# A change to a kernel

A Trainium2 kernel in raw Bass for eight cores. Each change is traced through the code before it is run; then its result is given, and at the end why.

## The inputs

From the reference program:

~~~python
D_MODEL = 1024
BATCH = 8
SEQ = 2048
DEPTH = 2
DEC_BATCH = 128
DEC_SEQ = 1
PAST_LEN = 16384
PAGE_SIZE = 128
N_MIXERS = 2
N_LAYERS_A = (DEPTH + 1) // 2
N_LAYERS_B = DEPTH // 2
D_FF = 2816
CONV_A_WIDTH = 31
CONV_B_WIDTH = 3
RMS_EPS = 1e-6
LN_EPS = 1e-5
FFN_RES_WEIGHT = 0.5
kernel_name = "hybrid_conformer_shortconv_decoder_step"
def setup_inputs(seed: int = 0) -> dict:
    key = jax.random.key(seed)
    ks = iter(jax.random.split(key, 32))
    f32 = jnp.float32
    D = D_MODEL
    def nrm(shape, scale):
        return jax.random.normal(next(ks), shape, f32) * scale
    def gain(shape):
        return 1.0 + 0.02 * jax.random.normal(next(ks), shape, f32)
    return {
        "x_prompt": nrm((BATCH, SEQ, D), 1.0),
        "x_sample": nrm((DEC_BATCH, DEC_SEQ, D), 1.0),
        "state_conv_a": nrm((N_LAYERS_A, DEC_BATCH, CONV_A_WIDTH - 1, D), 1.0),
        "state_conv_b": nrm((N_LAYERS_B, DEC_BATCH, CONV_B_WIDTH - 1, D), 1.0),
        "ffn1_norm": gain((DEPTH, D)),
        "ffn1_w_gate": nrm((DEPTH, D, D_FF), D ** -0.5),
        "ffn1_w_up": nrm((DEPTH, D, D_FF), D ** -0.5),
        "ffn1_w_down": nrm((DEPTH, D_FF, D), D_FF ** -0.5),
        "mix_norm": gain((DEPTH, D)),
        "ffn2_norm": gain((DEPTH, D)),
        "ffn2_w_gate": nrm((DEPTH, D, D_FF), D ** -0.5),
        "ffn2_w_up": nrm((DEPTH, D, D_FF), D ** -0.5),
        "ffn2_w_down": nrm((DEPTH, D_FF, D), D_FF ** -0.5),
        "final_norm": gain((D,)),
        "a_w_pw1": nrm((N_LAYERS_A, D, 2 * D), D ** -0.5),
        "a_b_pw1": nrm((N_LAYERS_A, 2 * D), 0.02),
        "a_w_dw": nrm((N_LAYERS_A, CONV_A_WIDTH, D), CONV_A_WIDTH ** -0.5),
        "a_b_dw": nrm((N_LAYERS_A, D), 0.02),
        "a_ln_g": gain((N_LAYERS_A, D)),
        "a_ln_b": nrm((N_LAYERS_A, D), 0.02),
        "a_w_pw2": nrm((N_LAYERS_A, D, D), D ** -0.5),
        "a_b_pw2": nrm((N_LAYERS_A, D), 0.02),
        "b_w_in": nrm((N_LAYERS_B, D, 3 * D), D ** -0.5),
        "b_w_conv": nrm((N_LAYERS_B, CONV_B_WIDTH, D), CONV_B_WIDTH ** -0.5),
        "b_w_out": nrm((N_LAYERS_B, D, D), D ** -0.5),
    }
~~~

## The kernel

This version passes the check below. Parts that the changes do not touch are left out, as marked.

~~~python
import collections
import contextlib
import numpy as np
import concourse.bass as bass
import concourse.mybir as mybir
from concourse.bass_utils import run_bass_kernel_spmd
F32 = mybir.dt.float32
BF16 = mybir.dt.bfloat16
U8 = mybir.dt.uint8
I16 = mybir.dt.int16
U32 = mybir.dt.uint32
AF = mybir.ActivationFunctionType
ALU = mybir.AluOpType
AX = mybir.AxisListType
NCORES = 8
D = 1024
DFF = 2816
SEQ = 2048
NSAMP = 16
TT = SEQ + NSAMP
KC = 8
CA_W = 31
CB_W = 3
TILES = [(0, 412), (412, 412), (824, 412), (1236, 412), (1648, 416)]
NT = len(TILES)
LASTP = SEQ - TILES[-1][0]
PW2_NEEDS = [(0,), (1,), (2,), (3,), (3, 4)]
CONV_TILES = [(0, 512), (512, 512), (1024, 512), (1536, 512), (2048, 16)]
FFN_GROUPS = [(0, 6), (6, 8), (14, 8)]
RMS_EPS = 1e-6
LN_EPS = 1e-5
C_FFN1N = (0, 8)
C_MIXN = (16, 24)
C_FFN2N = (32, 40)
C_FINN = 48
C_BPW1 = 56
C_BDW = 72
C_LNG = 80
C_LNB = 88
C_BPW2 = 96
C_WDW = 104
C_WCB = 352
C_ID32 = 376
C_EPS_RMS = 408
C_EPS_LN = 409
NCONST = 416
PH = 4
PW = SEQ // PH
JTAPS = [9, 9, 8, 8]
JOFF = [0, 9, 18, 26]
NTAP = 34
VPAD = 8
VW = VPAD + PW
NG = D // 32
DG_SLOTS = 3
NSLOT = 6
SLOT_ELEMS = 2048
HB_W = 2080
O_X = 0
O_XN = O_X + KC * TT * 4
O_HB = O_XN + KC * TT * 2
O_WR = O_HB + KC * HB_W * 2
O_CONST = O_WR + NSLOT * SLOT_ELEMS * 2
O_WQP = O_CONST + NCONST * 4
O_MASK = O_WQP + NG * NTAP * 4
O_ONES = O_MASK + 64
O_ST = O_ONES + 256
O_RS = O_ST + 4096
O_SQ = O_RS + 4096
O_S = O_SQ + 8192
O_CB = O_S
O_DG = O_CB + 16384
O_SM = O_DG + DG_SLOTS * 4 * 9 * 32 * 2
O_VLAST = O_SM
O_VS = O_VLAST + 1024
O_SA = O_VS + 512
O_SO = O_SA + 3840
O_TS = O_SO + 1920
O_CSB = O_TS + 128
O_QS = O_CSB + 512
O_U = O_S
O_T = O_U + 16384
O_SB = O_T + 8192
O_ACCB = max(O_SB + 4096, O_QS + 512)
ARENA = O_ACCB + 1024
class Prog:
    ENGS = ("pe", "act", "dve", "pool", "sp")
    def __init__(self):
        self.ops = {e: [] for e in self.ENGS}
        self.cnt = {}
        self.waited = {e: {} for e in self.ENGS}
    def tick(self, sem, amount):
        self.cnt[sem] = self.cnt.get(sem, 0) + amount
        return (sem, self.cnt[sem])
    def wait(self, eng, tk):
        if tk is None:
            return
        sem, val = tk
        if self.waited[eng].get(sem, 0) >= val:
            return
        self.waited[eng][sem] = val
        self.ops[eng].append(("wait", sem, val))
    def emit(self, eng, fn, waits=(), sem="auto", amount=1):
        for w in waits:
            self.wait(eng, w)
        if sem == "auto":
            sem = "p_" + eng
        tk = None
        if sem is not None:
            tk = self.tick(sem, amount)
        self.ops[eng].append(("op", fn, (sem, amount) if sem is not None else None))
        return tk
def build_program(stop_after=6):
    nc = bass.Bass("TRN2", target_bir_lowering=False)
    P = Prog()
    def din(name, shape):
        return nc.dram_tensor(name, list(shape), F32, kind="ExternalInput").ap()
    def dout(name, shape):
        return nc.dram_tensor(name, list(shape), F32, kind="ExternalOutput").ap()
# ... lines 120 to 139 left out
    vb = nc.dram_tensor("vb", [D, SEQ], BF16, kind="Internal").ap()
    es = contextlib.ExitStack()
    arena = es.enter_context(nc.sbuf_tensor("arena", [128, ARENA], U8))
    psum = es.enter_context(nc.psum_tensor("ps", [128, 8, 512], F32))
    def view(off, shape, dt):
        isz = 4 if dt in (F32, U32) else 2
        n = int(np.prod(shape))
        v = arena[:, off:off + n * isz].bitcast(dt)
        if len(shape) == 1:
            return v
        if len(shape) == 2:
            return v.rearrange("p (a b) -> p a b", a=shape[0])
        if len(shape) == 3:
            return v.rearrange("p (a b c) -> p a b c", a=shape[0], b=shape[1])
        raise ValueError
    X = view(O_X, [KC, TT], F32)
    XN = view(O_XN, [KC, TT], BF16)
    HB = view(O_HB, [KC, HB_W], BF16)
    WR = view(O_WR, [NSLOT, SLOT_ELEMS], BF16)
    CONST = view(O_CONST, [NCONST], F32)
    ONES = view(O_ONES, [128], BF16)
    ST = view(O_ST, [2, 512], F32)
    RS = view(O_RS, [2, 512], F32)
    SQ = view(O_SQ, [KC, 512], BF16)
    SQF = view(O_SQ, [4, 512], F32)
    SQA = view(O_HB + 4 * HB_W * 2, [7, 512], F32)
    ACCB0 = view(O_HB + 4 * HB_W * 2 + 14336, [512], BF16)
    ACCB = view(O_ACCB, [512], BF16)
    CB = view(O_CB, [KC, 512], F32)
    WQP = view(O_WQP, [NG, NTAP], U32)
    WQP16 = view(O_WQP, [NG * NTAP, 2], BF16)
    WQF = view(O_DG, [NG * NTAP], F32)
    MASK32 = view(O_MASK, [16], U32)
    MASK16 = view(O_MASK, [32], I16)
    DGW = view(O_DG, [DG_SLOTS * 4, 9, 32], BF16)
    DGW32 = view(O_DG, [DG_SLOTS * 4, 9, 16], U32)
    V4 = view(O_HB, [NG, VW], BF16)
    VST = view(O_CB, [4, SEQ], BF16)
    VLAST = view(O_VLAST, [KC, 8, PH], F32)
    VS = view(O_VS, [KC, NSAMP], F32)
    SA = view(O_SA, [2, NSAMP, 30], F32)
    SO = view(O_SO, [NSAMP, 30], F32)
    CSB = view(O_CSB, [KC, NSAMP], F32)
    CBB_S = view(O_QS, [KC, NSAMP], BF16)
    CQ_S = view(O_QS + 256, [KC, NSAMP], BF16)
    UR = view(O_U, [2, SEQ], F32)
    TR_A = view(O_T, [SEQ], F32)
    US = view(O_SB, [KC, NSAMP], F32)
    TSS = view(O_SB + 512, [KC, NSAMP], F32)
    UBL = view(O_SB + 1024, [KC, 2], F32)
    SBO = view(O_SB + 1088, [KC, NSAMP * 2], F32)
    SBI = view(O_SB + 2112, [KC, NSAMP * 2], F32)
    TAS = view(O_SB + 3136, [NSAMP], F32)
    TBS = view(O_SB + 3200, [NSAMP], F32)
    C4 = view(O_SQ, [2, 512], F32)
    CBB = XN[:, 0:4, 1536:2048]
    CQ = XN[:, 4:8, 1536:2048]
    MV = view(O_SQ + 4096, [2, 512], F32)
    def ccol(c0, n=1):
        return CONST[:, c0:c0 + n]
    class Banks:
        def __init__(self):
            self.free = [[] for _ in range(8)]
            self.rr = 0
            self.srr = 0
            self.nrot = 6
        def get(self, n):
            out = []
            for _ in range(n):
                out.append(self.rr)
                self.rr = (self.rr + 1) % self.nrot
            return out
        def stat(self):
            b = 6 + self.srr
            self.srr ^= 1
            return b
        def wait_free(self, b):
            for tk in self.free[b]:
                P.wait("pe", tk)
            self.free[b] = []
        def release(self, b, *tks):
            self.free[b] = [t for t in tks if t is not None]
    PS = Banks()
    def slot_view(slot, shape):
        n = int(np.prod(shape))
        return WR[:, slot, 0:n].rearrange("p (a b) -> p a b", a=shape[0])
    class WRing:
        def __init__(self):
            self.units = []
            self.next_dma = 0
            self.free_slots = [(i, None) for i in range(NSLOT)]
            self.slot_of = {}
            self.load_tk = {}
            self.cursor = 0
            self.half_tk = {}
        def plan(self, src, shape, tag):
            self.units.append((src, shape, tag))
        def topup(self, limit=None):
            while self.next_dma < (limit or len(self.units)) and self.free_slots:
                v = self.next_dma
                slot, ftk = self.free_slots.pop(0)
                src, shape, _ = self.units[v]
                dst = slot_view(slot, shape)
                tk = P.emit("pool", (lambda e, dst=dst, src=src: e.dma_start(out=dst, in_=src)),
                            waits=[ftk], sem="w%d" % slot, amount=16)
                self.load_tk[v] = tk
                self.slot_of[v] = slot
                self.next_dma += 1
        def first_pair(self, gate):
            for half in range(2):
                for v in range(2):
                    src, shape, _ = self.units[v]
                    dst = slot_view(v, shape)
                    c0 = half * 128
                    tk = P.emit("pool", (lambda e, dst=dst, src=src, c0=c0: e.dma_start(
                        out=dst[:, :, c0:c0 + 128], in_=src[:, :, c0:c0 + 128])),
                        waits=[gate], sem=("w%d" if half else "wh%d") % v, amount=16)
                    if half:
                        self.load_tk[v] = tk
                        self.slot_of[v] = v
                    else:
                        self.half_tk[v] = tk
            self.free_slots = self.free_slots[2:]
            self.next_dma = 2
        def acquire(self, tag):
            u = self.cursor
            assert self.units[u][2] == tag, (self.units[u][2], tag)
            self.cursor += 1
            self.topup()
            assert u in self.load_tk, "weight ring exhausted (too many units held)"
            return u, slot_view(self.slot_of[u], self.units[u][1]), self.load_tk[u]
        def release(self, u, tk):
            self.free_slots.append((self.slot_of[u], tk))
            self.topup()
    W = WRing()
    ld_x = {}
    X_PIECES = [4, 2, 2, 1, 1]
    def colblock(wmat, c0, width=256):
        return wmat[:, c0:c0 + width].rearrange("(k p) f -> p k f", p=128)
    def rowblock(wmat, r0, nrows_chunks, c0, width=256):
        return wmat[r0 * 128:(r0 + nrows_chunks) * 128, c0:c0 + width].rearrange("(r p) f -> p r f", p=128)
    def plan_ffn(name, wg, wu, wd):
        for (j0, n) in FFN_GROUPS:
            for jp in range(0, n, 2):
                W.plan(colblock(wg, (j0 + jp) * 128), [KC, 256], name + "g%d" % (j0 + jp))
                W.plan(colblock(wu, (j0 + jp) * 128), [KC, 256], name + "u%d" % (j0 + jp))
            for mp in range(4):
                W.plan(rowblock(wd, j0, n, mp * 256), [n, 256], name + "d%d_%d" % (j0, mp))
    phases = ["ffn1_0", "mixA", "ffn2_0", "ffn1_1", "mixB", "ffn2_1", "final"]
    if stop_after >= 0:
        plan_ffn("f10", w_f1g[0], w_f1u[0], w_f1d[0])
# ... lines 291 to 310 left out
    x_w = {}
    xn_tk = [[None] * KC for _ in range(NT)]
    st_free = [None, None]
    st_rr = [0]
# ... lines 315 to 317 left out
    acc_free = [None]
    accb_free = {}
    out_tks = []
    def st_next():
        s = st_rr[0]
        st_rr[0] ^= 1
        return s
    xsrc = xT.rearrange("(c p) t -> p c t", p=128)
    def load_x(ti, eng):
        t0, w = TILES[ti]
        n = KC // X_PIECES[ti]
        for j in range(X_PIECES[ti]):
            x_tk[ti] = ld_x[ti, j] = P.emit(eng, (lambda e, t0=t0, w=w, c0=j * n, c1=(j + 1) * n: e.dma_start(
                out=X[:, c0:c1, t0:t0 + w], in_=xsrc[:, c0:c1, t0:t0 + w])), sem="ld_x%d_%d" % (ti, j), amount=16)
    load_x(0, "sp")
    c_tk = P.emit("sp", lambda e: e.dma_start(out=CONST, in_=consts), sem="ld_c", amount=16)
    for ti in range(1, NT):
        if ti == 1:
            W.first_pair(ld_x[0, 0])
        elif ti < 4:
            W.topup(limit=2 * ti)
        load_x(ti, "pool")
    def x_ld(ti, c):
        return ld_x[ti, c * X_PIECES[ti] // KC]
    wq_tk = P.emit("sp", lambda e: e.dma_start(out=WQF, in_=wq), waits=[x_tk[4]], sem="ld_wq", amount=16)
    ones_tk = P.emit("dve", lambda e: e.memset(ONES, 1.0))
    P.wait("pe", ones_tk)
    def warm_up(n):
        if n == 0:
            return
        (b,) = PS.get(1)
        PS.wait_free(b)
        w = TILES[0][1]
        tk = None
        for j in range(n):
            tk = P.emit("pe", (lambda e, b=b, w=w: e.matmul(
                psum[:, b, 0:w], ONES, ONES[:, 0:1].broadcast_to([128, w]), start=True, stop=True)),
                sem="auto" if j == n - 1 else None)
        PS.release(b, tk)
    class Norm:
        def __init__(self, gcol, final=False):
            self.gcol = gcol
            self.final = final
            self.stat = {}
            self.sq = {}
            self.ring = SQF
            self.accb = {}
            self.add_tk = {}
            self.tail_sq = None
            self.nsq = 0
            self.used = {}
        def sq_chunk(self, ti, m, tk):
            t0, w = TILES[ti]
            split = self.final and ti == NT - 1
            if split and m >= KC - 2:
                a = P.emit("act", (lambda e, m=m, t0=t0, w=w: e.activation(
                    out=HB[:, m, 0:w], in_=X[:, m, t0:t0 + w], func=AF.Square)), waits=[tk])
                self.tail_sq = a
                return
            nr = self.ring.shape[1] - 1
            n = self.nsq
            self.nsq += 1
            buf = self.ring[:, 1 + n % nr, :]
            last = m == (KC - 3 if split else KC - 1)
            guard = self.used[n - nr] if n >= nr else acc_free[0]
            a = P.emit("act", (lambda e, m=m, t0=t0, w=w, buf=buf: e.activation(
                out=buf[:, 0:w], in_=X[:, m, t0:t0 + w], func=AF.Square)), waits=[tk, guard, sq_free[0], sq_guard[0]])
            self.sq[ti, m] = (a, buf, n)
            if m == 0:
                return
            acc = self.ring[:, 0, :]
            a0, in0, n0 = self.sq[ti, m - 1]
            if m > 1:
                in0 = acc
            accb = self.accb.get(ti, ACCB)
            bfree = accb_free.get(ti in self.accb) if last else None
            self.add_tk[ti, m] = self.used[n] = P.emit("pool", (
                lambda e, w=w, buf=buf, in0=in0, acc=acc, accb=accb, last=last: e.tensor_tensor(
                    out=accb[:, 0:w] if last else acc[:, 0:w], in0=in0[:, 0:w], in1=buf[:, 0:w], op=ALU.add)),
                waits=[a0, a, self.add_tk.get((ti, m - 1)), acc_free[0] if m == 1 else None, bfree])
            if m == 1:
                self.used[n0] = self.used[n]
            if last:
                acc_free[0] = self.add_tk[ti, m]
                self.sq[ti] = self.add_tk[ti, m]
        def pieces_sq(self, ti):
            t0, w = TILES[ti]
            n = KC // X_PIECES[ti]
            self.sq_in = []
            for j in range(X_PIECES[ti]):
                c0 = j * n
                self.sq_in.append(P.emit("act", (lambda e, t0=t0, w=w, c0=c0, n=n: e.activation(
                    out=SQ[:, c0:c0 + n, 0:w], in_=X[:, c0:c0 + n, t0:t0 + w], func=AF.Square)),
                    waits=[ld_x[ti, j], sq_free[0]]))
        def pieces_sum(self, ti, warm):
# ... lines 413 to 417 left out
            for c in range(KC):
# ... lines 419 to 423 left out
                if c % n == n - 1:
                    warm_up(warm[c // n])
            sq_free[0] = p1
            self.stat[ti] = (bank, p1)
        def part1b(self, ti):
# ... lines 429 to 432 left out
            P.wait("pe", a1)
            cols = [self.accb.get(ti, ACCB)[:, 0:w]]
            if self.tail_sq is not None and ti == NT - 1:
                P.wait("pe", self.tail_sq)
                cols += [HB[:, m, 0:w] for m in (KC - 2, KC - 1)]
# ... lines 438 to 444 left out
        def rstd(self, ti):
            t0, w = TILES[ti]
            bank, p1 = self.stat.pop(ti)
            a2 = P.emit("act", (lambda e, w=w, bank=bank: e.activation(out=RS[:, 0, 0:w], in_=psum[:, bank, 0:w], func=AF.Ln,
                                                                         scale=1.0 / D, bias=ccol(C_EPS_RMS))),
                        waits=[p1, rs_free[0], c_tk])
            P.wait("act", a2)
            self.rs_bank = bank
            self.rs_tk = P.emit("act", (lambda e, w=w, bank=bank: e.activation(
                out=psum[:, bank, 0:w], in_=RS[:, 0, 0:w], func=AF.Exp, scale=-0.5)), waits=[x_tk[ti]])
            rs_free[0] = self.rs_tk
        def apply(self, ti, c):
            t0, w = TILES[ti]
            dst = X if self.final else XN
            d = P.emit("dve", (lambda e, c=c, t0=t0, w=w, dst=dst, gcol=self.gcol, bank=self.rs_bank: e.scalar_tensor_tensor(
                out=dst[:, c, t0:t0 + w], in0=X[:, c, t0:t0 + w], scalar=ccol(gcol + c), in1=psum[:, bank, 0:w],
                op0=ALU.mult, op1=ALU.mult)), waits=[c_tk, self.rs_tk])
            if self.final:
                if c % 2 == 1:
                    c0 = c - 1
                    out_tks.append(P.emit("act" if ti == NT - 1 and c in (1, 5) else "sp", (lambda e, c0=c0, c=c, t0=t0, w=w: e.dma_start(
                        out=ydst[:, c0:c + 1, t0:t0 + w], in_=X[:, c0:c + 1, t0:t0 + w])),
                        waits=[d], sem="out", amount=16))
            if c == KC - 1:
                PS.release(self.rs_bank, d)
                if self.final:
                    x_tk[ti] = d
            if not self.final:
                xn_tk[ti][c] = d
    later = collections.deque()
    def queue_norm(nrm, ti, rest=0):
        later.append((nrm, ti, -1))
        for _ in range(rest):
            later.append((nrm, ti, KC))
        for c in range(KC):
            later.append((nrm, ti, c))
    def pump(n, hold=False):
        while later and n > 0:
            if hold and later[0][1] == NT - 1 and later[0][2] < 0:
                return
            nrm, ti, c = later.popleft()
            if c < 0:
                nrm.part1b(ti)
                nrm.rstd(ti)
                continue
            if c < KC:
                nrm.apply(ti, c)
            n -= 1
    def need(ti):
        while any(t == ti for (_, t, _) in later):
            pump(1)
    SUM_AT = 3
    NORMAL_ORDER = [(jj, ti) for jj in range(2) for ti in range(NT)]
    FIRST_ORDER = [(0, 0), (0, 1), (1, 0), (1, 1), (0, 2), (1, 2), (0, 3), (1, 3), (0, 4), (1, 4)]
    def tiled_final_stage(emit_item, nxt):
        for ti in range(NT):
            for m in range(KC):
                emit_item(ti, m)
                if nxt is not None:
                    if not nxt.final:
                        pump(1)
                    elif ti < NT - 1:
                        pump(2)
                    elif SUM_AT <= m < KC - 1:
                        pump(1)
                    if m == (SUM_AT - 1 if nxt.final and ti == NT - 1 else SUM_AT) and ti > 0:
                        queue_norm(nxt, ti - 1)
        if nxt is not None:
            queue_norm(nxt, NT - 1)
    def start_group(acquire, release, products, gate):
        nrm = norms[0]
        nrm.ring = view(O_CB, [8, 512], F32)
        nrm.accb = {3: view(O_RS + 3072, [512], BF16)}
        def norm_in(ti, warm):
            nrm.pieces_sum(ti, warm)
            nrm.rstd(ti)
            for c in range(KC):
                nrm.apply(ti, c)
        nrm.pieces_sq(0)
        norm_in(0, (5, 2, 2, 6))
        nrm.pieces_sq(1)
        acquire(0)
        waiting = [products(hj, 0) for hj in (0, 1)]
        norm_in(1, (0, 10))
        for it in waiting:
            gate(*it)
        acquire(2)
        acquire(4)
        order = [(0, 1), (1, 1), (2, 0), (3, 0), (2, 1), (3, 1)]
        order += [(hj, 2) for hj in range(4)] + [(hj, ti) for ti in range(3) for hj in (4, 5)]
        order += [(2 * jp + j, ti) for jp in range(3) for ti in (3, 4) for j in range(2)]
        squares = {5: (3, 0), 7: (3, 4), 9: (4, 0), 11: (4, 4)}
        sums = {11: 3, 14: 4}
        for i, (hj, ti) in enumerate(order):
            gate(*products(hj, ti))
            if i == 1:
                nrm.pieces_sq(2)
            if i == 3:
                norm_in(2, (0, 0))
            if i in squares:
                tt, c0 = squares[i]
                for c in range(c0, c0 + 4):
                    nrm.sq_chunk(tt, c, x_ld(tt, c))
            pump(4)
            if i in sums:
                queue_norm(nrm, sums[i])
            if (hj, ti) in ((1, 4), (3, 4), (5, 4)):
                release(hj - 1)
    def ffn(name, nxt, start=False, hold=3, rate=2):
        last_pe = None
        for gi, (j0, n) in enumerate(FFN_GROUPS):
            h_tk = [None] * 5
            pairs = {}
            def acquire(jp):
                pairs[jp] = W.acquire(name + "g%d" % (j0 + jp)), W.acquire(name + "u%d" % (j0 + jp))
            def release(jp):
                for (u, _, _) in pairs[jp]:
                    W.release(u, last_pe)
            def products(hj, ti):
                nonlocal last_pe
                (ug, wgv, ltg), (uu, wuv, ltu) = pairs[hj - hj % 2]
                jj = hj % 2
                t0, w = TILES[ti]
                need(ti)
                bg, bu = PS.get(2)
                if jj == 0:
                    ltg, ltu = W.half_tk.get(ug, ltg), W.half_tk.get(uu, ltu)
                P.wait("pe", ltg)
                PS.wait_free(bg)
                for k in range(KC):
                    P.wait("pe", xn_tk[ti][k])
                    P.emit("pe", (lambda e, k=k, jj=jj, t0=t0, w=w, bg=bg, wgv=wgv: e.matmul(
                        psum[:, bg, 0:w], wgv[:, k, jj * 128:(jj + 1) * 128], XN[:, k, t0:t0 + w],
                        start=(k == 0), stop=(k == KC - 1))), sem=None)
                P.wait("pe", ltu)
                PS.wait_free(bu)
                for k in range(KC):
                    pk = P.emit("pe", (lambda e, k=k, jj=jj, t0=t0, w=w, bu=bu, wuv=wuv: e.matmul(
                        psum[:, bu, 0:w], wuv[:, k, jj * 128:(jj + 1) * 128], XN[:, k, t0:t0 + w],
                        start=(k == 0), stop=(k == KC - 1))), sem="auto" if k == KC - 1 else None)
                last_pe = pk
                return hj, ti, bg, bu, pk
            def gate(hj, ti, bg, bu, pk):
                t0, w = TILES[ti]
                s = st_next()
                a = P.emit("act", (lambda e, s=s, w=w, bg=bg: e.activation(out=ST[:, s, 0:w], in_=psum[:, bg, 0:w], func=AF.Silu)),
                           waits=[pk, st_free[s]])
                dd = P.emit("dve", (lambda e, s=s, w=w, bu=bu, hj=hj, t0=t0: e.tensor_tensor(
                    out=HB[:, hj, t0:t0 + w], in0=ST[:, s, 0:w], in1=psum[:, bu, 0:w], op=ALU.mult)), waits=[a])
                PS.release(bg, a)
                PS.release(bu, dd)
                st_free[s] = dd
                h_tk[ti] = dd
            if start and gi == 0:
                start_group(acquire, release, products, gate)
            else:
                for jp in range(0, n, 2):
                    acquire(jp)
                    first = (gi == 0 and jp == 0)
                    for it_i, (jj, ti) in enumerate(FIRST_ORDER if first else NORMAL_ORDER):
                        gate(*products(jp + jj, ti))
                        pump(rate if it_i < hold else max(rate, 3), hold=it_i < hold)
                    release(jp)
            def down_item(m, ti, wdv, lt, sq=None):
                nonlocal last_pe
                t0, w = TILES[ti]
                mm = m % 2
                (b,) = PS.get(1)
                PS.wait_free(b)
                P.wait("pe", h_tk[ti])
# ... lines 615 to 620 left out
                dd = P.emit("dve", (lambda e, m=m, t0=t0, w=w, b=b: e.scalar_tensor_tensor(
                    out=X[:, m, t0:t0 + w], in0=psum[:, b, 0:w], scalar=0.5, in1=X[:, m, t0:t0 + w],
                    op0=ALU.mult, op1=ALU.add)), waits=[x_w.get((m, ti), x_ld(ti, m)), pk])
                PS.release(b, dd)
                x_w[(m, ti)] = dd
# ... lines 626 to 636 left out
            else:
                us = [W.acquire(name + "d%d_%d" % (j0, mp)) for mp in range(4)]
                tiled_final_stage(lambda ti, m: down_item(m, ti, us[m // 2][1], us[m // 2][2], nxt), nxt)
                for (ud, _, _) in us:
                    W.release(ud, last_pe)
        return last_pe
    def mixer_a(prev_pe, nxt):
        ID32 = CONST[:, C_ID32:C_ID32 + 32]
        WDW = CONST[:, C_WDW:C_WDW + KC * CA_W].rearrange("p (c k) -> p c k", c=KC)
# ... lines 646 to 653 left out
        def relay_store(c, tk):
            vst_free[c % 4] = P.emit("sp", (lambda e, c=c: e.dma_start(
                out=vb[c * 128:(c + 1) * 128, :], in_=VST[:, c % 4, :])), waits=[tk, zp], sem="vs%d" % c, amount=16)
            vb_tk[c] = vst_free[c % 4]
        def relay_load(c):
            vbc = vb[c * 128:(c + 1) * 128, :].rearrange("(g r) (q t) -> q r g t", g=4, q=PH)
            for q in range(PH):
                rl_tk[c] = P.emit("sp", (lambda e, c=c, q=q: e.dma_start(
                    out=V4[32 * q:32 * q + 32, c * 4:c * 4 + 4, VPAD:VW], in_=vbc[q])),
                    waits=[vb_tk[c]], sem="rl%d" % c, amount=16)
        dg_tk = {}
        dg_free = [wqp_tk] * DG_SLOTS
        def build_taps(i):
            q, c = items[i]
            sl = i % DG_SLOTS
            n = JTAPS[q]
            P.wait("dve", wqp_tk)
            dg_tk[i] = P.emit("dve", (lambda e, q=q, c=c, sl=sl, n=n: e.tensor_tensor(
                out=DGW32[:, sl * 4:sl * 4 + 4, 0:n, :],
                in0=MASK32.unsqueeze(1).unsqueeze(1).broadcast_to([128, 4, n, 16]),
                in1=WQP[:, c * 4:c * 4 + 4, JOFF[q]:JOFF[q] + n].unsqueeze(3).broadcast_to([128, 4, n, 16]),
                op=ALU.bitwise_and)), waits=[dg_free[sl]])
# ... lines 676 to 681 left out
        def sa_load(c):
            sl = c % 2
            sa_ld[sl] = P.emit("sp", (lambda e, sl=sl, c=c: e.dma_start(
                out=SA[:, sl].rearrange("p s k -> p (s k)"), in_=sA[c * 128:(c + 1) * 128, :])),
                waits=[sa_free[sl]], sem="ld_sa%d" % sl, amount=16)
# ... lines 687 to 769 left out
        NITEM = len(items)
# ... lines 771 to 775 left out
        def cslot(i):
            s_ = i % 12
            if s_ < 8:
                return CB[:, s_, :]
            return ST[:, s_ - 8, :] if s_ < 10 else C4[:, s_ - 10, :]
        def cpair(i):
            s_ = i % 12
            if s_ < 8:
                return CB[:, s_:s_ + 2, :]
            return ST if s_ == 8 else C4
        def evict(i, b, pk):
            q, c = items[i]
            w8 = [pk]
            if i < 8:
                w8.append(vb_tk[4 + i // 2])
            if i >= 12:
                w8.append(silu_tk[i - 12])
            a = P.emit("act", (lambda e, c=c, b=b, i=i: e.activation(
                out=cslot(i), in_=psum[:, b, :], func=AF.Identity, bias=ccol(C_BDW + c), scale=1.0)), waits=w8)
            PS.release(b, a)
            return a
        def stat_ops(i, cev):
            r = i % 4
            if i % 2 == 1:
                P.emit("pool", (lambda e, r=r, i=i: e.tensor_tensor(
                    out=CBB[:, r, :], in0=cslot(i - 1), in1=cslot(i), op=ALU.add)), waits=[cev, q_free[r]])
            return P.emit("pool", (lambda e, r=r, i=i: e.tensor_tensor(out=CQ[:, r, :], in0=cslot(i), in1=cslot(i), op=ALU.mult)),
                          waits=[cev, q_free[r]])
        def stat_banks(q):
            return (6, 7) if q % 2 == 0 else (4, 5)
        def stat_mm(i, tk):
            q, c = items[i]
            s1b, s2b = stat_banks(q)
            r = i % 4
            if c == 0:
# ... lines 811 to 814 left out
            for bk, mv, c_first in ((s1b, CBB, 1), (s2b, CQ, 0)):
                if bk == s1b and c % 2 == 0:
                    continue
                for g in range(4):
                    t = P.emit("pe", (lambda e, c=c, r=r, bk=bk, mv=mv, g=g, c_first=c_first: e.matmul(
                        psum[32 * g:32 * g + 32, bk, :], ONES[:, 0:32], mv[:, r, :],
                        start=(c == c_first), stop=(c == KC - 1), tile_position=(0, 32 * g))),
                        sem="auto" if (bk == s2b and g == 3) else None)
            q_free[r] = t
            return t
        def chain_square(w, st_last, banks):
            return P.emit("act", (lambda e, w=w, s1b=banks[0]: e.activation(
                out=MV[:, 0, 0:w], in_=psum[:, s1b, 0:w], func=AF.Square, scale=1.0 / D)), waits=[st_last, mv_free[0]])
        def chain_var(w, a2, banks):
            mv_free[0] = P.emit("dve", (lambda e, w=w, s2b=banks[1]: e.scalar_tensor_tensor(
                out=MV[:, 1, 0:w], in0=psum[:, s2b, 0:w], scalar=1.0 / D, in1=MV[:, 0, 0:w],
                op0=ALU.mult, op1=ALU.subtract)), waits=[a2])
            return mv_free[0]
        def chain_rstd(w, m3, banks):
            a3 = P.emit("act", (lambda e, w=w: e.activation(out=RS[:, 0, 0:w], in_=MV[:, 1, 0:w], func=AF.Ln, scale=1.0,
                                                            bias=ccol(C_EPS_LN))), waits=[m3, rs_free[0]])
            P.wait("act", a3)
            rs_free[0] = P.emit("act", (lambda e, w=w, s2b=banks[1]: e.activation(
                out=psum[:, s2b, 0:w], in_=RS[:, 0, 0:w], func=AF.Exp, scale=-0.5)))
            return rs_free[0]
        def z_mean(i):
            q = items[i][0]
            s1b = stat_banks(q)[0]
            z_tk[i] = P.emit("dve", (lambda e, i=i, s1b=s1b: e.scalar_tensor_tensor(
                out=cpair(i), in0=psum[:, s1b:s1b + 1, :].broadcast_to([128, 2, 512]), scalar=-1.0 / D, in1=cpair(i),
                op0=ALU.mult, op1=ALU.add)))
            if i % KC == KC - 2:
                PS.release(s1b, z_tk[i])
        def z_rstd(i, d3):
            s2b = stat_banks(items[i][0])[1]
            P.wait("dve", d3)
            P.wait("dve", z_tk[i])
            z_tk[i] = P.emit("dve", (lambda e, i=i, s2b=s2b: e.tensor_tensor(
                out=cpair(i), in0=cpair(i), in1=psum[:, s2b:s2b + 1, :].broadcast_to([128, 2, 512]), op=ALU.mult)))
            if i % KC == KC - 2:
                PS.release(s2b, z_tk[i])
        def silu_pair(i):
            for ii in (i, i + 1):
                q, c = items[ii]
                silu_tk[ii] = P.emit("act", (lambda e, ii=ii, q=q, c=c: e.activation(
                    out=XN[:, c, q * PW:(q + 1) * PW], in_=cslot(ii), func=AF.Silu, bias=ccol(C_LNB + c), scale=ccol(C_LNG + c))),
                    waits=[z_tk[i]])
                cx_tk[q] = silu_tk[ii]
        def sample_stats():
            P.emit("pool", lambda e: e.tensor_copy(out=CBB_S, in_=CSB), waits=[cs_tk[0]])
            return P.emit("pool", lambda e: e.tensor_tensor(out=CQ_S, in0=CSB, in1=CSB, op=ALU.mult))
        def sample_mm(tk):
            banks = tuple(PS.get(2))
            P.wait("pe", tk)
            t = None
            for bk, mv in zip(banks, (CBB_S, CQ_S)):
                PS.wait_free(bk)
                for c in range(KC):
                    t = P.emit("pe", (lambda e, c=c, bk=bk, mv=mv: e.matmul(
                        psum[:, bk, 0:NSAMP], ONES, mv[:, c, :], start=(c == 0), stop=(c == KC - 1))),
                        sem="auto" if c == KC - 1 else None)
            return banks, t
        def sample_apply(d3, banks):
            bc = [128, KC, NSAMP]
            def step(in1, op, w):
                return P.emit("dve", (lambda e, in1=in1, op=op: e.tensor_tensor(out=CSB, in0=CSB, in1=in1, op=op)), waits=w)
            z = P.emit("dve", (lambda e, s1b=banks[0]: e.scalar_tensor_tensor(
                out=CSB, in0=psum[:, s1b:s1b + 1, 0:NSAMP].broadcast_to(bc), scalar=-1.0 / D, in1=CSB,
                op0=ALU.mult, op1=ALU.add)), waits=[d3])
            z = step(psum[:, banks[1]:banks[1] + 1, 0:NSAMP].broadcast_to(bc), ALU.mult, [z])
            for bk in banks:
                PS.release(bk, z)
            z = step(CONST[:, C_LNG:C_LNG + KC].unsqueeze(2).broadcast_to(bc), ALU.mult, [z])
            z = step(CONST[:, C_LNB:C_LNB + KC].unsqueeze(2).broadcast_to(bc), ALU.add, [z])
            cx_tk[4] = P.emit("act", lambda e: e.activation(out=XN[:, :, SEQ:SEQ + NSAMP], in_=CSB, func=AF.Silu), waits=[z])
        us = [W.acquire("pw2_%d" % mp) for mp in range(4)]
        def pw2_item(ti, m):
            nonlocal last_pe
            t0, w = TILES[ti]
            _, w2v, lt = us[m // 2]
            mm = m % 2
            (b,) = PS.get(1)
            PS.wait_free(b)
            for need in PW2_NEEDS[ti]:
                P.wait("pe", cx_tk[need])
            P.wait("pe", lt)
            pk = None
            for k in range(KC):
                pk = P.emit("pe", (lambda e, k=k, mm=mm, t0=t0, w=w, b=b, w2v=w2v: e.matmul(
                    psum[:, b, 0:w], w2v[:, k, mm * 128:(mm + 1) * 128], XN[:, k, t0:t0 + w],
                    start=(k == 0), stop=(k == KC - 1))), sem="auto" if k == KC - 1 else None)
            last_pe = pk
            def update():
                dd = P.emit("dve", (lambda e, m=m, t0=t0, w=w, b=b: e.scalar_tensor_tensor(
                    out=X[:, m, t0:t0 + w], in0=psum[:, b, 0:w], scalar=ccol(C_BPW2 + m), in1=X[:, m, t0:t0 + w],
                    op0=ALU.add, op1=ALU.add)), waits=[x_w.get((m, ti), x_ld(ti, m)), pk])
                PS.release(b, dd)
                x_w[(m, ti)] = dd
                x_tk[ti] = dd
                return dd
            return update
        stat_tk = {}
        chain_of = {}
        PS.nrot = 4
        PS.rr = 0
# ... lines 920 to 923 left out
        def ln_dve(ti, c):
            i0 = ti * KC
            if c == 2:
                z_mean(i0)
            elif c == 3:
                z_mean(i0 + 2)
                z_rstd(i0, chain_of[ti])
            elif c == 4:
                z_rstd(i0 + 2, None)
            elif c in (5, 7):
                z_mean(i0 + (4 if c == 5 else 6))
            elif c in (6, 8):
                z_rstd(i0 + (4 if c == 6 else 6), None)
        def ln_act(ti, c):
            if c == 2:
                chain_of[ti] = chain_rstd(PW, chain_of[ti], stat_banks(ti))
            elif c in (3, 4, 6, 8):
                silu_pair(ti * KC + {3: 0, 4: 2, 6: 4, 8: 6}[c])
        PW2_AT = {20: 0, 21: 1, 22: 2, 23: 3, 25: 4, 27: 5, 29: 6, 31: 7}
        smp = None
        update0 = None
        for i, (ti, c) in enumerate(items):
            (b,) = PS.get(1)
            PS.wait_free(b)
            P.wait("pe", dg_tk[i])
            P.wait("pe", rl_tk[c])
            pk = None
            sl = i % DG_SLOTS
            n = JTAPS[ti]
            for j in range(n):
                for g in range(4):
                    last = (j == n - 1 and g == 3)
                    pk = P.emit("pe", (lambda e, j=j, g=g, c=c, b=b, sl=sl, n=n: e.matmul(
                        psum[32 * g:32 * g + 32, b, :], DGW[:, sl * 4 + g, j, :],
                        V4[:, c * 4 + g, VPAD - j:VPAD - j + PW],
                        start=(j == 0), stop=(j == n - 1), tile_position=(0, 32 * g))),
                        sem="auto" if last else None)
            last_pe = pk
            dg_free[sl] = pk
            if 3 <= i + 2 < NITEM:
                build_taps(i + 2)
            if update0 is not None:
                update0()
                update0 = None
            lti, lc = (ti - 1, c) if c >= 2 else (ti - 2, c + KC)
            if lti >= 0:
                ln_dve(lti, lc)
            if i == 1:
                smp = sample_stats()
            elif i == 5:
                banks_s, t_s = sample_mm(smp)
                m3_s = chain_var(NSAMP, chain_square(NSAMP, t_s, banks_s), banks_s)
                d3_s = chain_rstd(NSAMP, m3_s, banks_s)
            elif i == 6:
                sample_apply(d3_s, banks_s)
            a = evict(i, b, pk)
            stat_tk[i] = stat_ops(i, a)
            if lti >= 0:
                ln_act(lti, lc)
            if i >= 2:
                st_last = stat_mm(i - 2, stat_tk[i - 2])
            if c == 1 and ti > 0:
                chain_of[ti - 1] = chain_var(PW, chain_square(PW, st_last, stat_banks(ti - 1)), stat_banks(ti - 1))
            if i in PW2_AT:
                update0 = pw2_item(0, PW2_AT[i])
        TAIL_LN = {3: 2, 4: 3, 6: 4, 7: 5, 8: 6, 9: 7, 10: 8}
        def tail_step(k):
            if k == 0:
                ln_dve(PH - 2, 8)
                ln_act(PH - 2, 8)
                stat_mm(NITEM - 2, stat_tk[NITEM - 2])
            elif k == 1:
                st_l = stat_mm(NITEM - 1, stat_tk[NITEM - 1])
                chain_of[PH - 1] = chain_var(PW, chain_square(PW, st_l, stat_banks(PH - 1)), stat_banks(PH - 1))
                ln_act(PH - 1, 2)
            elif k in TAIL_LN:
                ln_dve(PH - 1, TAIL_LN[k])
                if k > 3:
# ... lines 1002 to 1004 left out
        TAIL_SQ = {3: (0, 1), 4: (2, 3), 5: (4,), 6: (5, 6), 7: (7,)}
        if nxt is not None:
            nxt.ring = SQA
            nxt.accb = {0: ACCB0, 2: ACCB0, 4: ACCB0}
            sums = {(2, 3): 0, (3, 2): 1, (4, 1): 2, (4, 7): 3}
        for ti in range(1, NT):
            if ti == 3:
                PS.nrot = 6
            for m in range(KC):
                pw2_item(ti, m)()
                if nxt is not None:
                    todo = [(ti, m)]
                    if ti == 1:
                        todo = [(0, c) for c in range(KC)] if m == 0 else [(1, c) for c in TAIL_SQ.get(m, ())]
                    for (tt, c) in todo:
                        nxt.sq_chunk(tt, c, x_w[(c, tt)])
                if ti < 3:
                    tail_step((ti - 1) * KC + m)
                pump(1)
                if (ti, m) in sums:
                    queue_norm(nxt, sums[ti, m], 2 if ti == 2 else 0)
        if nxt is not None:
            queue_norm(nxt, NT - 1)
        st_free[0] = silu_tk[20]
        st_free[1] = silu_tk[21]
# ... lines 1030 to 1035 left out
    def mixer_b(prev_pe, nxt):
        WCB = CONST[:, C_WCB:C_WCB + KC * CB_W].rearrange("p (c k) -> p c k", c=KC)
# ... lines 1038 to 1049 left out
        def acquire(kind, cp):
            units[kind, cp] = W.acquire("bin%s%d" % (kind, cp))
        def gemm(kind, c, ti):
# ... lines 1053 to 1056 left out
            need(ti)
            (bk,) = PS.get(1)
            P.wait("pe", lt)
            PS.wait_free(bk)
# ... lines 1061 to 1090 left out
        def u_states(c, du, dus):
            nonlocal ubl_tk, sbo_tk
            ub = c % 2
            ubl_tk = P.emit("act", (lambda e, ub=ub, c=c: e.activation(
                out=UBL[:, c, :], in_=UR[:, ub, PW * 3 - 1:SEQ:PW], func=AF.Copy)), waits=[du, sb_tk])
            P.emit("act", (lambda e, c=c: e.activation(out=SBO4[:, c, :, 0], in_=SBI4[:, c, :, 1], func=AF.Copy)),
                   waits=[sb_tk])
            sbo_tk = P.emit("act", (lambda e, c=c: e.activation(out=SBO4[:, c, :, 1], in_=US[:, c, :], func=AF.Copy)),
                            waits=[dus])
        def t_of(c):
            return TR_A if c < KC - 1 else UR[:, c % 2 ^ 1, :]
        def conv_stage(c, du, dus):
            ub = c % 2
            TR = t_of(c)
# ... lines 1105 to 1111 left out
            def tap(k, o0, o1, i0):
                return P.emit("dve", (lambda e, ub=ub, c=c, k=k, o0=o0, o1=o1, i0=i0: e.scalar_tensor_tensor(
                    out=TR[:, o0:o1], in0=UR[:, ub, i0:i0 + o1 - o0], scalar=WCB[:, c, k:k + 1], in1=TR[:, o0:o1],
                    op0=ALU.mult, op1=ALU.add)))
# ... lines 1116 to 1130 left out
        def y_stage(c):
            TR = t_of(c)
            for ti, (t0, w) in enumerate(TILES):
                wp = w if ti < NT - 1 else LASTP
                bb, pk = gemm("b", c, ti)
                P.wait("dve", t_tk[c])
                yy = P.emit("dve", (lambda e, c=c, t0=t0, wp=wp, bb=bb: e.tensor_tensor(
                    out=HB[:, c, t0:t0 + wp], in0=TR[:, t0:t0 + wp], in1=psum[:, bb, 0:wp], op=ALU.mult)), waits=[pk])
                if ti == NT - 1:
                    t_free[0] = yy
                    P.wait("dve", tss_tk[c])
# ... lines 1142 to 1145 left out
        for cp in range(KC // 2):
# ... lines 1147 to 1151 left out
            else:
                order = [(c0 + j, ti) for j in range(2) for ti in range(NT)]
            for (c, ti) in order:
                du, dus = u_item(c, ti)
                if ti < NT - 1:
                    continue
                u_states(c, du, dus)
# ... lines 1159 to 1167 left out
        W.release(units["b", 3][0], last_pe)
        out_tks.append(P.emit("sp", lambda e: e.dma_start(out=nbp.rearrange("(c p) k -> p c k", p=128), in_=UBL),
                              waits=[ubl_tk], sem="out", amount=16))
        out_tks.append(P.emit("sp", lambda e: e.dma_start(out=nbs.rearrange("(c p) s -> p c s", p=128), in_=SBO),
                              waits=[sbo_tk], sem="out", amount=16))
        us = [W.acquire("bout%d" % mp) for mp in range(4)]
        def bout_item(ti, m):
# ... lines 1175 to 1177 left out
            mm = m % 2
            (b,) = PS.get(1)
            PS.wait_free(b)
            P.wait("pe", xn_tk_b[ti])
            P.wait("pe", lt)
            pk = None
            for k in range(KC):
                pk = P.emit("pe", (lambda e, k=k, mm=mm, t0=t0, w=w, b=b, wov=wov: e.matmul(
                    psum[:, b, 0:w], wov[:, k, mm * 128:(mm + 1) * 128], HB[:, k, t0:t0 + w],
                    start=(k == 0), stop=(k == KC - 1))), sem="auto" if k == KC - 1 else None)
            dd = P.emit("dve", (lambda e, m=m, t0=t0, w=w, b=b: e.tensor_tensor(
                out=X[:, m, t0:t0 + w], in0=psum[:, b, 0:w], in1=X[:, m, t0:t0 + w], op=ALU.add)),
                waits=[x_w.get((m, ti), x_ld(ti, m)), pk])
            PS.release(b, dd)
            x_w[(m, ti)] = dd
            x_tk[ti] = dd
            last_pe = pk
            if nxt is not None:
                nxt.sq_chunk(ti, m, dd)
        tiled_final_stage(bout_item, nxt)
        for (uo, _, _) in us:
            W.release(uo, last_pe)
        return last_pe
    xn_tk_b = [None] * 5
    ydst = yT.rearrange("(c p) t -> p c t", p=128)
    norms = [Norm(C_FFN1N[0]), Norm(C_MIXN[0]), Norm(C_FFN2N[0]), Norm(C_FFN1N[1]), Norm(C_MIXN[1]), Norm(C_FFN2N[1]),
             Norm(C_FINN, final=True)]
    def nx(i):
        return norms[i + 1] if i + 1 <= stop_after else None
    last = None
    if stop_after >= 0:
        last = ffn("f10", nx(0), start=True)
    if stop_after >= 1:
        last = mixer_a(last, nx(1))
    if stop_after >= 2:
        last = ffn("f20", nx(2), rate=4)
    if stop_after >= 3:
        last = ffn("f11", nx(3))
    if stop_after >= 4:
        last = mixer_b(last, nx(4))
    if stop_after >= 5:
        last = ffn("f21", nx(5))
    while later:
        pump(KC)
    if stop_after < 6:
        for ti, (t0, w) in enumerate(TILES):
            out_tks.append(P.emit("sp", (lambda e, t0=t0, w=w: e.dma_start(out=ydst[:, :, t0:t0 + w], in_=X[:, :, t0:t0 + w])),
                                  waits=[x_tk[ti]], sem="out", amount=16))
    for sem in ("out", "so"):
        if sem in P.cnt:
            P.wait("sp", (sem, P.cnt[sem]))
    assert W.cursor == len(W.units) and W.next_dma == len(W.units)
    sem_names = sorted(P.cnt.keys())
    sems = {n: es.enter_context(nc.semaphore(n)) for n in sem_names}
    handles = {"pe": None, "act": None, "dve": None, "pool": None, "sp": None}
    def replay(name, eng):
        fuse = name in ("pe", "act", "dve")
        ops = P.ops[name]
        pend = []
        for op in ops:
            if op[0] == "wait":
                pend.append(op)
                continue
            fused = None
            if fuse and pend:
                fused = pend.pop()
            for w_ in pend:
# ... lines 1245 to 1253 left out
    with nc.Block() as block:
        @block.tensor
        def _(e):
            replay("pe", e)
        @block.scalar
        def _(e):
            replay("act", e)
        @block.vector
        def _(e):
            replay("dve", e)
        @block.gpsimd
        def _(e):
            replay("pool", e)
        @block.sync
        def _(e):
            replay("sp", e)
# ... lines 1270 to 1273 left out
    def fm(v):
        return np.asarray(v, f).reshape(KC, 128).T
# ... lines 1276 to 1294 left out
def _pack_taps(inp):
    f = np.float32
    wdw = np.asarray(inp["a_w_dw"][0], f)
    out = np.zeros((PH, 32, NG, NTAP), f)
    for p in range(PH):
        for j in range(JTAPS[p]):
            for q in range(PH):
                k = CA_W - 1 - p - PH * j + q
                if 0 <= k < CA_W:
                    out[q, :, :, JOFF[p] + j] = wdw[k].reshape(NG, 32).T
    return out.reshape(128, NG * NTAP)
def _phases(a):
    return a.reshape(SEQ // PH, PH, D).transpose(1, 0, 2).reshape(SEQ, D)
def _times(a):
    return a.reshape(PH, SEQ // PH, D).transpose(1, 0, 2).reshape(SEQ, D)
_NC_CACHE = {}
# ... lines 1311 to 1362 left out
~~~

## The check

Each version is built for the chip and then run in the instruction-level simulator with its race detector on. The run must end, and the outputs must be finite and agree with the reference within bounds. A version can fail by a data race, a semaphore race, a deadlock, NaN or inf, wrong values, a read of memory that it has not written, or a refusal by the build. The simulator fills memory that was never written with NaN and refuses most reads of bytes that still belong to an earlier tile. The race detector takes semaphore waits and drains, with what follows from them, as order. Queue order serves between TensorE's matmuls and transposes, except in the row-tile case below; on another engine it does not order a compute instruction's write after an earlier compute instruction's read, whatever the distance. It also counts as data races, when nothing orders them, two engines on one PSUM bank and 32-partition quadrant, reads included; two matmuls from different row tiles of one tiling mode into one bank and quadrant; and two Pool instructions in which different Q7 cores both read or both write the same 16 partitions, the cores being counted from each operand's start partition. A wait on an engine's compute instruction covers its earlier compute instructions. Most reads of SBUF or PSUM bytes last written under another tensor's name are refused, padding included.

## Change 1, to the kernel above

~~~diff
--- before.py
+++ after.py
@@ -247,6 +247,8 @@
                 self.next_dma += 1
         def first_pair(self, gate):
             for half in range(2):
+                if half:
+                    load_x(1, "pool")
                 for v in range(2):
                     src, shape, _ = self.units[v]
                     dst = slot_view(v, shape)
@@ -336,7 +338,8 @@
             W.first_pair(ld_x[0, 0])
         elif ti < 4:
             W.topup(limit=2 * ti)
-        load_x(ti, "pool")
+        if ti > 1:
+            load_x(ti, "pool")
     def x_ld(ti, c):
         return ld_x[ti, c * X_PIECES[ti] // KC]
     wq_tk = P.emit("sp", lambda e: e.dma_start(out=WQF, in_=wq), waits=[x_tk[4]], sem="ld_wq", amount=16)
@@ -508,7 +511,7 @@
                     elif SUM_AT <= m < KC - 1:
                         pump(1)
                     if m == (SUM_AT - 1 if nxt.final and ti == NT - 1 else SUM_AT) and ti > 0:
-                        queue_norm(nxt, ti - 1)
+                        queue_norm(nxt, ti - 1, 1 if nxt.final and ti == NT - 1 else 0)
         if nxt is not None:
             queue_norm(nxt, NT - 1)
     def start_group(acquire, release, products, gate):
@@ -524,8 +527,10 @@
         norm_in(0, (5, 2, 2, 6))
         nrm.pieces_sq(1)
         acquire(0)
-        waiting = [products(hj, 0) for hj in (0, 1)]
-        norm_in(1, (0, 10))
+        waiting = [products(0, 0)]
+        warm_up(8)
+        norm_in(1, (4, 4))
+        waiting.append(products(1, 0))
         for it in waiting:
             gate(*it)
         acquire(2)
@@ -545,7 +550,7 @@
                 tt, c0 = squares[i]
                 for c in range(c0, c0 + 4):
                     nrm.sq_chunk(tt, c, x_ld(tt, c))
-            pump(4)
+            pump(8 if i == 15 else 4)
             if i in sums:
                 queue_norm(nrm, sums[i])
             if (hj, ti) in ((1, 4), (3, 4), (5, 4)):
@@ -864,7 +869,7 @@
             P.emit("pool", lambda e: e.tensor_copy(out=CBB_S, in_=CSB), waits=[cs_tk[0]])
             return P.emit("pool", lambda e: e.tensor_tensor(out=CQ_S, in0=CSB, in1=CSB, op=ALU.mult))
         def sample_mm(tk):
-            banks = tuple(PS.get(2))
+            banks = stat_banks(1)
             P.wait("pe", tk)
             t = None
             for bk, mv in zip(banks, (CBB_S, CQ_S)):
@@ -886,6 +891,8 @@
                 PS.release(bk, z)
             z = step(CONST[:, C_LNG:C_LNG + KC].unsqueeze(2).broadcast_to(bc), ALU.mult, [z])
             z = step(CONST[:, C_LNB:C_LNB + KC].unsqueeze(2).broadcast_to(bc), ALU.add, [z])
+            return z
+        def sample_silu(z):
             cx_tk[4] = P.emit("act", lambda e: e.activation(out=XN[:, :, SEQ:SEQ + NSAMP], in_=CSB, func=AF.Silu), waits=[z])
         us = [W.acquire("pw2_%d" % mp) for mp in range(4)]
         def pw2_item(ti, m):
@@ -968,15 +975,21 @@
             lti, lc = (ti - 1, c) if c >= 2 else (ti - 2, c + KC)
             if lti >= 0:
                 ln_dve(lti, lc)
-            if i == 1:
+            if i == 3:
                 smp = sample_stats()
             elif i == 5:
                 banks_s, t_s = sample_mm(smp)
-                m3_s = chain_var(NSAMP, chain_square(NSAMP, t_s, banks_s), banks_s)
-                d3_s = chain_rstd(NSAMP, m3_s, banks_s)
             elif i == 6:
-                sample_apply(d3_s, banks_s)
+                smp = chain_var(NSAMP, smp, banks_s)
+            elif i == 7:
+                smp = sample_apply(smp, banks_s)
             a = evict(i, b, pk)
+            if i == 5:
+                smp = chain_square(NSAMP, t_s, banks_s)
+            elif i == 6:
+                smp = chain_rstd(NSAMP, smp, banks_s)
+            elif i == 7:
+                sample_silu(smp)
             stat_tk[i] = stat_ops(i, a)
             if lti >= 0:
                 ln_act(lti, lc)
@@ -1202,6 +1215,7 @@
     ydst = yT.rearrange("(c p) t -> p c t", p=128)
     norms = [Norm(C_FFN1N[0]), Norm(C_MIXN[0]), Norm(C_FFN2N[0]), Norm(C_FFN1N[1]), Norm(C_MIXN[1]), Norm(C_FFN2N[1]),
              Norm(C_FINN, final=True)]
+    norms[6].ring = view(O_CB, [8, 512], F32)
     def nx(i):
         return norms[i + 1] if i + 1 <= stop_after else None
     last = None
~~~

### Trace

1. The diff, in order.
 - `first_pair`: `load_x(1, "pool")` moves between the two halves. Semaphores wh0/wh1, ld_x1_0/1, w0/w1; memory X tile 1.
 - Load loop: tile 1 is no longer loaded there.
 - `tiled_final_stage`: one `rest` item for the final norm at ti = 4.
 - `start_group`: `products(0, 0)`, then `warm_up(8)`, `norm_in(1, (4, 4))`, then `products(1, 0)`, then both gates. Touches rotating PSUM banks.
 - `pump(8 if i == 15 else 4)`: queue pace only.
 - `sample_mm`: banks become `stat_banks(1)` = (4, 5).
 - `sample_apply` split, `sample_silu` added; sample steps spread over i = 3, 5, 6, 7. Touches CSB, CBB_S, CQ_S, MV, RS, XN sample columns.
 - `norms[6].ring` becomes an 8x512 fp32 view at O_CB.

2. Loads. `first_pair` runs once, at ti = 1. The name `load_x` is a local of `build_program` defined before that call, so the closure resolves. Pool queue: wh0, wh1, two pieces of tile 1, w0, w1, then tile 2. Each piece of tile 1 is still issued exactly once, because the loop now has `if ti > 1`. `x_tk[1]` and `ld_x[1, j]` are set before any user. Each semaphore keeps a total of 16. Closed.

3. `queue_norm(nxt, 3, 1)` at ti = 4, m = 2. Does the extra item delay the PE read of ACCB past the Pool write for tile 4? The queue is: -1, KC, 0..7. The `pump(1)` at m = 3 takes the -1 item without counting it, so part1b and rstd are still emitted at m = 3; then the rest item uses the count. Tile 4's last add is at m = 5, after that. The applies of tile 3 shift by one and are drained later. Closed.

4. `start_group`: which banks do the products and warm-ups get? `Banks.get` hands out `rr` and steps modulo `nrot` = 6; it does not test whether a bank is in use. `wait_free(b)` waits only for the tokens in `free[b]`, and those are put there by `release`.
 - `norm_in(0, (5, 2, 2, 6))`: X_PIECES[0] = 4, so n = 2 and a warm-up follows c = 1, 3, 5, 7. All four counts are nonzero, giving banks 0, 1, 2, 3 and rr = 4. The head of `pieces_sum` is left out; assume its stat bank is 6 or 7 from `stat()`.
 - `products(0, 0)`: `bg, bu = PS.get(2)` gives bg = 4, bu = 5; rr = 0. The gate is not emitted, so neither is released.
 - `warm_up(8)`: bank 0; rr = 1.
 - `norm_in(1, (4, 4))`: X_PIECES[1] = 2, n = 4, warm-ups after c = 3 and c = 7: banks 1 and 2; rr = 3.
 - `products(1, 0)`: bg = 3, bu = 4.

5. Is bank 4 still live at that point? It holds the gate product of (0, 0). Its reader is `out=ST[:, s, 0:w], in_=psum[:, bg, 0:w], func=AF.Silu`, emitted only in `for it in waiting: gate(*it)`, after `products(1, 0)`. The token `PS.release(bg, a)` comes after that. So `PS.wait_free(bu)` with bu = 4 finds an empty list and adds no wait.

6. Does the count depend on the unseen start of the rotation? Between bg of (0, 0) and the end of `products(1, 0)` there are 2 + 1 + 2 + 2 = 7 bank requests over 6 banks. Whatever rr was at the start, the seventh is the first again; an extra `get` in the hidden lines would only make the overlap larger. The earlier order made 2 + 2 = 4 requests before any more, plus one for `warm_up(10)` (`warm_up(0)` returns before `get`): 5, which fit. The overlap is new.

7. Does some other edge order the Silu before the second writer? The PE's waits before the up matmuls of (1, 0) are: the half-load tokens wh0/wh1, `xn_tk[0][k]` (DVE applies of tile 0), bank waits on PE's own warm-up tokens, and stat waits from `norm_in(1)`, which concern squares of tile 1. None is the ACT token of Silu (0, 0), which sits later on the ACT queue than the rstd of tile 1. In the other direction, that Silu waits on `pk` of `products(0, 0)` and on `st_free[0]` = None; the later `pk` of (1, 0) is awaited only by the second Silu. So the ACT read of bank 4 and the PE writes with `start=(k == 0)` into bank 4, columns 0 to 411, all four quadrants, are unordered both ways. By the Trainium skill's PSUM page, an unsynchronised TensorE write and ScalarE read of one bank and quadrant is a collision that the chip does not arbitrate. If the PE comes first, Silu (0, 0) also takes the wrong product, a values fault on top. This suspicion does not close.

8. Remaining places. `pump(8)` at i = 15 empties items of tile 4 (queued at i = 14) sooner; each apply waits on `self.rs_tk`, and the products of tile 4 still call `need`. Closed.

9. Sample statistics. With `nrot` = 4 in the mixer, banks 4 and 5 are outside the rotation. `stat_banks(0)` is (6, 7) for phase 0. The first phase-1 use is item 8, whose `stat_mm` is emitted at i = 10, and `sample_apply` releases both banks at i = 7; the lines under `if c == 0` are left out, so whether `wait_free` is there is not seen. CBB_S and CQ_S are written at i = 3 and read by PE at i = 5 behind `smp`; Pool completion covers both writes. `chain_square` waits on `t_s`, `chain_var` on the square, `chain_rstd` on `m3`, `sample_apply` on `d3`, `sample_silu` on `z`. The values pass through `smp` in the right order: square at i = 5, var then rstd at i = 6, apply then Silu at i = 7. Closed as far as printed. `cx_tk[4]` is set before `PW2_NEEDS[4]` asks for it.

10. Ring of `norms[6]`: 8 x 512 x 4 = 16384 bytes at O_CB, exactly the span of UR. UR's last DVE reads are in `y_stage` of mixer B; X updates in the last FFN come behind them on DVE, and each square waits on such a token `dd`. The ring does not reach O_T. Slots 1 to 7 reuse through `self.used[n - nr]`. Closed.

11. Weighing. One fault stands: in `start_group`, up product (1, 0) is written into the bank that still holds unread gate product (0, 0), certain from the counting and met at the very start of the first FFN. No wait cycle arises from it, because missing waits cannot block. Wrong values are possible from the same place, but the unordered PE write and ACT read exist on every schedule, so the race detector should report them first. The forecast is a data race on that PSUM bank.

Verdict before the run: it fails with a data race (chance of passing: 3 in 100).

### Result

The version failed with a data race.

~~~text
PsumBankConflict: PSUM bank conflict (core 0): Activation READ(ps) and the earlier PE WRITE(ps) both use PSUM bank 4, partitions 0-31, and nothing orders them: the earlier instruction is PE instruction #79 and engine Activation is only synchronized with PE instructions through #59.
Prior Instruction I-127 :  PE Matmult out=[dt.float32@ps_set+2048:[[4096, 128], [1, 412]]] in=[dt.bfloat16@arena_set+47472:[[106208, 128], [1, 412]], dt.bfloat16@arena_set+70144:[[106208, 128], [1, 128]]] start_tensor_calc=False stop_tensor_calc=True tile_size=(128, 128) tile_position=(0, 0)  update:S[p_pe]++1
Current Instruction I-14458 : ACT Activation out=[dt.float32@arena_set+40816:[[53104, 128], [1, 412]]] in=[dt.float32@ps_set+2048:[[4096, 128], [1, 412]], 0, 1, 0] func=ActivationFunctionType.Silu  update:S[p_act]++1
~~~

## Trying a fix

Steps 4 to 7 found this fault. I-127 is the k = 7 up matmul of `products(1, 0)` (moving offset 47472, XN chunk 7); `ps_set+2048` is bank 4. I-14458 is Silu (0, 0), ordered only behind PE #59, not #79. `products(1, 0)` must see that Silu's release.

~~~diff
--- before.py
+++ after.py
@@ -531,7 +531,6 @@
         warm_up(8)
         norm_in(1, (4, 4))
-        waiting.append(products(1, 0))
-        for it in waiting:
-            gate(*it)
+        gate(*waiting[0])
+        gate(*products(1, 0))
         acquire(2)
         acquire(4)
~~~

Bank 4 is released with the token of Silu (0, 0) before `products(1, 0)` requests it, so `PS.wait_free(bu)` makes PE wait. ACT and DVE keep their order. That Silu needs only the earlier product and the preceding ACT work, none of which waits for `products(1, 0)`, so no cycle arises. All warm-ups and their places stay. The remaining risk is a hidden fault in the sample banks, where the `c == 0` lines of `stat_mm` are left out. Chance of passing: 90 in 100.

The patched version passed the check.

The run confirms that the race is gone and that no second fault shows in the simulator; the patched version was not run on a chip. The patch cures the fault, keeping every warm-up and all of change 1's other hunks, though none was tested alone. It gives up issuing the up matmuls of (1, 0) ahead of Silu (0, 0). "`products(1, 0)` must see that Silu's release" is too strong: six bank requests instead of seven would also do.

## Why change 1 failed

The rule is that a bank from `Banks.get` is protected only once `release` has stored its reader's token: `get` steps `rr` modulo 6 without checking use, and `wait_free` waits for stored tokens alone. Before the change, five requests were made from the first product's gate bank, itself counted, up to the emission of its gate, so no bank came round again before that point. After it there were seven. The checker's rule is the message's; the Trainium skill's PSUM page says a TensorE write overlapping a ScalarE read of one bank and quadrant raises `PSUM_COLLISION`, so a chip is exposed too. The failing version on a chip is not run.

The trace in hindsight. The forecast was right. Steps 4 to 6 decided it. Step 7 has a false detail: it lists "the half-load tokens wh0/wh1" among the waits of (1, 0). There `jj` is 1, so `W.half_tk` is not consulted and the tokens are those of w0 and w1; they are DMA loads too, so the conclusion holds. Step 2 has two more false details: `W.topup(limit=2 * ti)` puts the loads of units 2 and 3 on the Pool queue between w1 and tile 2, and only wh0, wh1 and the `ld_x1` semaphores keep a total of 16, since w0 and w1 gain 16 again whenever their slot is refilled. Neither touches the verdict. Step 4 assumed the stat bank behind left-out `pieces_sum` lines; bank 4 in the message agrees with it. The patched version keeps the code of steps 2, 3, 8, 9 and 10, so its pass settles those doubts together in the simulator.

To carry over. When PSUM banks come from a rotating counter that does not check use, and a change puts bank requests between a product and the emission of its reader, count the requests from the one that gave out the unread bank, itself counted, to the last one before that reader is emitted. A count above the rotation length reuses the bank, and the bank's bookkeeping then adds no wait for that reader, so only some other edge could order the two.
